# A change to a kernel

A Trainium2 kernel in raw Bass. Each change is traced through the code before it is run; then its result is given, and at the end why.

## The inputs

From the reference program:

~~~python
D_MODEL = 1024
BATCH = 1
SEQ = 2048
DEPTH = 1
D_MIX = D_MODEL
HG_HEADS = 4
HG_DK = 128
HG_DV = 128
HG_WIDTH = HG_HEADS * HG_DV
HG_CHUNK = 64
AT_HEADS = 8
AT_HEAD_DIM = 64
AT_WIDTH = AT_HEADS * AT_HEAD_DIM
DILATED_PATTERNS = ((128, 1), (512, 4), (2048, 16))
ATT_BLOCK = 128
ROPE_THETA = 10000.0
NORM_EPS = 1e-6
IN_SPLITS = (HG_HEADS * HG_DK, HG_HEADS * HG_DK, HG_WIDTH, HG_WIDTH,
             AT_WIDTH, AT_WIDTH, AT_WIDTH, AT_WIDTH)
IN_COLS = sum(IN_SPLITS)
kernel_name = "hgrn2_dilated_attn_parallel_hybrid"
_drawn_inputs = setup_inputs
def setup_inputs(seed: int = 0) -> dict:
    key = jax.random.key(seed)
    ks = jax.random.split(key, 8)
    x = jax.random.normal(ks[0], (BATCH, SEQ, D_MODEL), jnp.float32)
    norm_w = 1.0 + 0.02 * jax.random.normal(ks[1], (DEPTH, D_MODEL), jnp.float32)
    w_in = jax.random.normal(ks[2], (DEPTH, D_MODEL, IN_COLS), jnp.float32) * D_MODEL ** -0.5
    hgrn_lb_logits = 0.5 * jax.random.normal(ks[3], (DEPTH + 1, HG_HEADS * HG_DK), jnp.float32)
    hg_norm_w = 1.0 + 0.02 * jax.random.normal(ks[4], (DEPTH, HG_HEADS * HG_DV), jnp.float32)
    w_out = jax.random.normal(ks[5], (DEPTH, D_MIX, D_MODEL), jnp.float32) * D_MIX ** -0.5
    final_norm_w = 1.0 + 0.02 * jax.random.normal(ks[6], (D_MODEL,), jnp.float32)
    return {"x": x, "norm_w": norm_w, "w_in": w_in, "hgrn_lb_logits": hgrn_lb_logits,
            "hg_norm_w": hg_norm_w, "w_out": w_out, "final_norm_w": final_norm_w}
def setup_inputs(seed=0):
    import zlib
    import numpy as np
    out = dict(_drawn_inputs(seed))
    spreads = {}
    factors = {'norm_w': 4.613, 'hgrn_lb_logits': 2.71, 'hg_norm_w': 7.514, 'final_norm_w': 2.738}
    for name, (base, spread) in spreads.items():
        noise = np.random.default_rng([zlib.crc32(name.encode()), seed]).standard_normal(out[name].shape)
        drawn = base * np.exp(spread * noise) if base else spread * noise
        out[name] = __import__('jax').numpy.asarray(drawn.astype(out[name].dtype))
    for name, factor in factors.items():
        out[name] = (out[name] * factor).astype(out[name].dtype)
    return out
~~~

## The kernel

This version passes the check below. Parts that the changes do not touch are left out, as marked.

~~~python
import itertools
from contextlib import ExitStack
import numpy as np
import concourse.bass as bass
from concourse import mybir
F32 = mybir.dt.float32
F32R = mybir.dt.float32r
I32 = mybir.dt.int32
ALU = mybir.AluOpType
ACT = mybir.ActivationFunctionType
P = 128
SEQ, D = 2048, 1024
KT_N = D // P
TILES = SEQ // P
HG_UNITS, AT_UNITS = 4, 4
DENSE = HG_UNITS
AT_BLOCKS = AT_UNITS * 4
AT_TILES = AT_UNITS * 16
HG_PIECES = 4 * (2 * HG_UNITS + 3)
GC = 256
PIECES = 4
X_SLOTS = 4
Q_SLOTS = 3
NEAR_SLOTS = 3
FAR_SLOTS = 6
AT_SLOTS = 3
MX_SLOTS = 4
BLOCKS = 4
BT = SEQ // BLOCKS
CH = BT // P
HD = 64
EPS = 1e-6
PARTS = 8
LEVELS = 5
MASKED = -1e30
ONE = 1
HG_STEPS = ([("P", 0), ("K", 0), ("L", 0), ("P", 1)] + [("T", t) for t in range(5)]
            + [("M", 0), ("K", 1), ("L", 1), ("P", 2), ("O", 0), ("T", 5), ("T", 6)]
            + [("M", 1), ("Z", 0), ("K", 2), ("L", 2), ("P", 3), ("O", 1), ("T", 7), ("T", 8)]
            + [("M", 2), ("Z", 1), ("K", 3), ("L", 3), ("T", 9), ("O", 2)] + [("T", t) for t in range(10, 15)]
            + [("M", 3), ("Z", 2), ("T", 15), ("O", 3), ("Z", 3)])
SPLIT_AT = {"prologue": (1, 4, 7, 10), "hgrn": (8, 10, 11, 13)}
def tiles_before(kind, b):
    return sum(k == "T" for k, _ in HG_STEPS[:HG_STEPS.index((kind, b))])
def odd_before(kind, b):
    return tiles_before(kind, b) // 2 * 2
def blocks_before(kind, tile):
    return sum(k == kind for k, _ in HG_STEPS[:HG_STEPS.index(("T", tile))])
def filler_parts():
    groups = []
    for n in range(AT_BLOCKS):
        if n + 1 < AT_BLOCKS:
            groups += [("A", n + 1), ("B", n + 1)]
        groups.append(("Z", n))
    return [(kind, n, part) for kind, n in groups for part in range(PARTS)]
def filler_bank(kind, n):
    if n == 0 and kind != "Z":
        return 0 if kind == "A" else 7
    index = 3 * n + {"A": -1, "B": 0, "Z": 4}[kind]
    return 7 if index % 2 else 0
def far_slot(tile, kk):
    n = tile // CH
    full, g = n // BLOCKS, n % BLOCKS
    return full * CH * 10 + CH * (g * (g + 1) // 2) + (tile % CH) * (g + 1) + kk
def far_runs(tile):
    runs, kk, many = [], 0, tile // CH % BLOCKS + 1
    while kk < many:
        run = min(many - kk, FAR_SLOTS - far_slot(tile, kk) % FAR_SLOTS)
        runs.append((kk, run))
        kk += run
    return runs
def far_loads(tile):
    return sum(len(far_runs(z)) for z in range(tile % 2, tile + 1, 2))
def build(nc, x, w_groups, w_units, w_out, norm_w, gate_g, lb_logits, final_w, rope, near_mask, far_mask, tri_masks, out):
    vg_dram = nc.dram_tensor("values_gates", (HG_UNITS, SEQ, GC), F32, kind="Internal").ap()
    v_dram = nc.dram_tensor("values", (2, SEQ, GC), F32, kind="Internal").ap()
    mixed_dram = nc.dram_tensor("mixed", (SEQ, D // 2), F32, kind="Internal").ap()
    at_dram = nc.dram_tensor("attended", (D // 2, SEQ), F32, kind="Internal").ap()
    wt_dram = nc.dram_tensor("mix_weights", (AT_BLOCKS, 2, 2, BT), F32, kind="Internal").ap()
    stat_dram = nc.dram_tensor("far_stats", (AT_BLOCKS, BT * 4), F32, kind="Internal").ap()
    with ExitStack() as ctx:
        BASE = 1152
        def at(name, start, shape, dt=F32):
            return nc.alloc_sbuf_tensor_at(name, [P] + list(shape), dt, offset=BASE + 4 * start)
        def sem(name):
            return ctx.enter_context(nc.semaphore(name))
        bank = [ctx.enter_context(nc.psum_tensor(f"bank{i}", [P, 512], F32)) for i in range(8)]
        U_HI, U_LO, W_AT, STAGE, IDENT, SG, VG, ROOM_AT, NW = 0, 16384, 32768, 40960, 41984, 42112, 42368, 42880, 57040
        ROOM = NW - ROOM_AT
        u_hi = at("u_hi", U_HI, [KT_N, SEQ], F32R)
        u_lo = at("u_lo", U_LO, [KT_N, SEQ], F32R)
        w_hi = [at(f"w_hi{s}", W_AT + 4096 * s, [KT_N, GC], F32R) for s in range(2)]
        w_lo = [at(f"w_lo{s}", W_AT + 4096 * s + 2048, [KT_N, GC], F32R) for s in range(2)]
        stage = [at(f"stage{s}", STAGE + 512 * s, [2, GC]) for s in range(2)]
        ident = at("ident", IDENT, [P])
        vg_tile = [at(f"vg_tile{s}", VG + GC * s, [GC]) for s in range(2)]
        sg_tile = [at(f"sg_tile{s}", SG + P * s, [P]) for s in range(2)]
        nw = at("nw", NW, [KT_N])
        room = at("room", ROOM_AT, [ROOM])
        class Room:
            def __init__(self):
                self.at = 0
            def take(self, *shape):
                n = int(np.prod(shape))
                a = room[:, self.at:self.at + n]
                self.at += n
                assert self.at <= ROOM, self.at
                if len(shape) == 2:
                    a = a.rearrange("p (a b) -> p a b", a=shape[0])
                elif len(shape) == 3:
                    a = a.rearrange("p (a b c) -> p a b c", a=shape[0], b=shape[1])
                return a
        r = Room()
        tri = r.take(3 * P).bitcast(I32).rearrange("p (m t) -> p m t", m=3)
        lb_all, omlb_all = r.take(HG_UNITS), r.take(HG_UNITS)
        lb, omlb = r.take(1), r.take(1)
        lb_in, lb_tmp = r.take(2, HG_UNITS), r.take(HG_UNITS)
        half_neg = r.take(16)
        g_all = r.take(HG_UNITS + 1, P)
        g_cur = r.take(P)
        qb, kb, fb, Ab, Rb, Vb = (r.take(BT) for _ in range(6))
        sgq, osq = r.take(BT), r.take(BT)
        base_k, base_q, lev8, lev16, lev32, lev64 = (r.take(BT) for _ in range(6))
        q_in = r.take(BT)
        st = r.take(CH, P)
        k_tok = r.take(CH, P)
        states = [r.take(CH, P) for _ in range(2)]
        tot = {h: r.take(BT // h) for h in (8, 16, 32, 64, 128)}
        vg_blk = [r.take(CH, GC) for _ in range(2)]
        ms_o, rs_o = r.take(CH), r.take(CH)
        p = Room()
        p.at = r.at - 2 * CH * GC - 2 * CH
        xt = [p.take(D) for _ in range(2)]
        p2 = Room()
        p2.at = (3 * P + 2 * HG_UNITS + 2 + 3 * HG_UNITS + 16 + (HG_UNITS + 1) * P + P)
        xn = [p2.take(D) for _ in range(2)]
        xsq = p2.take(D)
        un = [p2.take(KT_N, P) for _ in range(2)]
        xt += [p2.take(D) for _ in range(2)]
        ss, rstd = p2.take(TILES), p2.take(TILES)
        z_hi = at("z_hi", W_AT, [KT_N, P], F32R)
        z_lo = at("z_lo", W_AT + 1024, [KT_N, P], F32R)
        pT = [at(f"pT{s}", W_AT + 2048 + 512 * s, [4, P]) for s in range(3)]
        p_near = at("p_near", W_AT + 2048 + 1536, [2, 2 * P])
        near_m = at("near_m", SG, [2 * P])
        o_nf = at("o_nf", VG, [2, BT])
        spot = [VG + 2 * BT]
        def take(name, shape, dt=F32):
            where = spot[0]
            spot[0] += int(np.prod(shape))
            assert spot[0] <= NW, spot[0]
            return at(name, where, shape, dt), where
        ks = [take(f"ks{h}", [SEQ], F32R)[0] for h in range(2)]
        qd = [take(f"qd{s}", [2, BT], F32R)[0] for s in range(Q_SLOTS)]
        t1, t1_at = take("t1", [BT])
        r1, _ = take("r1", [BT])
        t2, t2_at = take("t2", [BT])
        t3, _ = take("t3", [BT])
        turned = [at("turned0", t1_at, [2, BT], F32R), at("turned1", t2_at, [2, BT], F32R)]
        tab, tab_at = take("tab", [2, BT])
        wide = at("wide", tab_at, [2, BT])
        far_v, _ = take("far_v", [FAR_SLOTS, P])
        near_v, _ = take("near_v", [NEAR_SLOTS, P])
        p_far, _ = take("p_far", [2, BT])
        far_m, _ = take("far_m", [BT])
        gate, _ = take("gate", [BT])
        st_near = [take(f"st_near{s}", [CH, 4])[0] for s in range(2)]
        st_far = [take(f"st_far{s}", [CH, 4])[0] for s in range(2)]
        st_farn = [take(f"st_farn{s}", [CH, 4])[0] for s in range(2)]
        top, ea, eb, den, tsum = (take(s, [CH, 2])[0] for s in ("top", "ea", "eb", "den", "tsum"))
        w16, _ = take("w16", [2, 2, CH])
        wo_hi = [at(f"wo_hi{s}", U_HI + 4096 * s, [KT_N, 512], F32R) for s in range(2)]
        wo_lo = [at(f"wo_lo{s}", U_HI + 8192 + 4096 * s, [KT_N, 512], F32R) for s in range(2)]
        wo_raw = [at(f"wo_raw{s}", U_HI + 8192 + 4096 * s, [KT_N, 512]) for s in range(2)]
        spot2 = [U_LO]
        def late(name, shape, dt=F32):
            where = spot2[0]
            spot2[0] += int(np.prod(shape))
            assert spot2[0] <= W_AT, spot2[0]
            return at(name, where, shape, dt)
        mT_hi = [late(f"mT_hi{s}", [KT_N, P], F32R) for s in range(2)]
        mT_lo = [late(f"mT_lo{s}", [KT_N, P], F32R) for s in range(2)]
        at_in = [late(f"at_in{s}", [4, P]) for s in range(AT_SLOTS)]
        mx = [late(f"mx{s}", [D // 2]) for s in range(MX_SLOTS)]
        xr = [late(f"xr{s}", [D]) for s in range(MX_SLOTS)]
        hh = [late(f"hh{s}", [D]) for s in range(2)]
# ... lines 187 to 211 left out
        mask_landed, s_ready, s_taken = sem("mask_landed"), sem("s_ready"), sem("s_taken")
        e_done, pt_mm, pt_near_far1 = sem("e_done"), sem("pt_mm"), sem("pt_near_far1")
        pt_far0, pv_mm, o_read = sem("pt_far0"), sem("pv_mm"), sem("o_read")
        nv_landed = [sem(f"nv_landed{s}") for s in range(NEAR_SLOTS)]
        fv_landed = [sem(f"fv_landed{s}") for s in range(2)]
# ... lines 217 to 236 left out
        AHEAD = 12
        def fillers(tile, first, many):
            at_ = AHEAD + 6 * tile + first
            return fill[at_:at_ + many]
        def dst_of(piece):
# ... lines 242 to 255 left out
        def gather_keys(queue, n, heads=(0, 1)):
            cols = slice((n % BLOCKS) * BT, (n % BLOCKS + 1) * BT)
            for h in heads:
                for z in range(2):
                    queue.dma_start(ks[h][64 * z:64 * z + 64, cols].bitcast(F32),
                                    turned[z][64 + 32 * h:96 + 32 * h, :, :].bitcast(F32)).then_inc(ks_landed, 16)
        def vz_bank(t, beside):
            return {"prologue": (bank[7], bank[0]), "hgrn": (bank[7], bank[4]), "dense": (bank[1], bank[2])}[beside][t % 2]
        def unit_pieces(v):
            first = HG_PIECES + 2 + 6 * (v - 1)
            return range(first, first + 6)
# ... lines 267 to 269 left out
        def _(sp):
            def after(semaphore, value):
                sp.wait_ge(semaphore, value)
                if not isinstance(value, int):
                    sp.sem_inc(passed_sp, 1)
            def load_piece(n, i):
                if not (isinstance(n, int) and 4 * n + i < 2):
                    after(lo_done, n * 4 + (i - 1))
                sp.dma_start(stage[i % 2][:, :, :],
                             w_groups[bass.ds(n, 1), :, 2 * i:2 * i + 2, :].rearrange("a p k c -> (a p) k c"))\
                    .then_inc(w_landed[i % 2], 16)
            def phase1_store(U, t, values=False):
                if values:
                    after(sig_done, U * 16 + (t + 1))
                    sp.dma_start(v_dram[U - HG_UNITS, t * P:(t + 1) * P, :], vg_tile[t % 2][:, :]).then_inc(vg_stored[t % 2], 16)
                    return
                after(gated, U * 16 + (t + 1))
                sp.dma_start(vg_dram[bass.ds(U, 1), t * P:(t + 1) * P, :].rearrange("a t c -> (a t) c"),
                             vg_tile[t % 2][:, :]).then_inc(vg_stored[t % 2], 16)
# ... lines 289 to 292 left out
            def load_x(t):
                sp.dma_start(xt[t % X_SLOTS], x[t * P:(t + 1) * P, :]).then_inc(x_landed[t % X_SLOTS], 16)
# ... lines 295 to 314 left out
                def load_vg(b):
                    if b == 0:
                        after(vg_stored[0], u * 128 + 128)
                        after(vg_stored[1], u * 128 + 128)
                    after(out_stored[b % 2], u * 32 + (16 * (b // 2) + ONE))
                    src = vg_dram[bass.ds(u, 1), b * BT:(b + 1) * BT, :]
                    sp.dma_start(vg_blk[b % 2], src.rearrange("a (c t) n -> (a t) c n", c=CH))\
                        .then_inc(vg_loaded[b % 2], 16)
# ... lines 323 to 345 left out
            def load_mixed(t):
                sp.dma_start(mx[t % MX_SLOTS][:, :], mixed_dram[t * P:(t + 1) * P, :]).then_inc(mx_landed[t % MX_SLOTS], 16)
            def load_residual(t):
                sp.dma_start(xr[t % MX_SLOTS][:, :], x[t * P:(t + 1) * P, :]).then_inc(xr_landed[t % MX_SLOTS], 16)
            def load_attended(t):
                sp.dma_start(at_in[t % AT_SLOTS][:, :, :],
                             at_dram.rearrange("(k p) s -> p k s", k=4)[:, :, t * P:(t + 1) * P]).then_inc(at_landed[t % AT_SLOTS], 16)
            def store_output(n):
                v, b = divmod(n, BLOCKS)
                sp.dma_start(at_dram[v * P:(v + 1) * P, b * BT:(b + 1) * BT], wide[:, 0, :]).then_inc(comb_stored, 16)
            after(out_stored[0], HG_UNITS * 32 + ONE)
            after(out_stored[1], HG_UNITS * 32 + ONE)
            def load_table(n):
                sp.dma_start(tab[:, :, :], rope[n % BLOCKS]).then_inc(tab_landed, 16)
            def load_unit_piece(piece):
                v, rest = (0, 4 + piece - HG_PIECES) if piece < HG_PIECES + 2 else divmod(piece - HG_PIECES + 4, 6)
                after(lo_done, piece - 1)
                sp.dma_start(stage[piece % 2][:, :, :].rearrange("p a b -> p (a b)"), w_units[v, rest]).then_inc(w_landed[piece % 2], 16)
            def load_near(T):
                v, t = divmod(T, TILES)
                src = v_dram[v // 2, t * P:(t + 1) * P, (v % 2) * P:(v % 2 + 1) * P]
                sp.dma_start(near_v[:, T % NEAR_SLOTS, :], src.rearrange("(m c) n -> c m n", c=CH))\
                    .then_inc(nv_landed[T % NEAR_SLOTS], 16)
            def load_far(T):
                v, t = divmod(T, TILES)
                for kk, many in far_runs(T):
                    z = far_slot(T, kk) % FAR_SLOTS
                    src = v_dram[v // 2, kk * BT:(kk + many) * BT, (v % 2) * P:(v % 2 + 1) * P]
                    sp.dma_start(far_v[:, z:z + many, :], src.rearrange("(k m c) n -> c m k n", c=CH, m=P)[T % CH])\
                        .then_inc(fv_landed[T % 2], 16)
            def gather_queries(n, h):
                for z in range(2):
                    src = turned[z][32 * h:32 * h + 32, :, :].bitcast(F32).rearrange("p a b -> p (a b)")
                    sp.dma_start(qd[(2 * n + h) % Q_SLOTS][64 * z:64 * z + 64, :, :].bitcast(F32).rearrange("p a b -> p (a b)"),
                                 src[:, None, :].to_broadcast([32, 2, 2 * BT])).then_inc(qd_landed[h], 16)
# ... lines 381 to 400 left out
            def load_far_stats(n):
                after(stat_stored, 16 * (n + 1))
                if n >= 2:
                    after(wts_ready, n - 1)
                sp.dma_start(st_farn[n % 2][:, :, :],
                             stat_dram[n].rearrange("(c t w) -> t c w", c=CH, w=4)).then_inc(stat_landed, 16)
            def store_weights(n):
                after(wt_read, n + 1)
                sp.dma_start(wt_dram[n].rearrange("f h (c t) -> (f h c) t", c=CH), wide[0:16, 0, 0:P]).then_inc(wt_stored, 16)
            def widen_weights(n):
                after(wt_stored, 16 * (n + 1))
                for h in range(2):
                    sp.dma_start(wide[HD * h:HD * h + HD, :, :], wt_dram[n, :, h, :][None, :, :].to_broadcast([HD, 2, BT]))\
                        .then_inc(wide_landed, 16)
            def load_out_weights(j):
                rows = slice(2 * (j % 4), 2 * (j % 4) + 2)
                sp.dma_start(wo_raw[j // 4][:, rows, :], w_out[j // 4, :, rows, :]).then_inc(wo_landed[j], 16)
            for T in range(AT_TILES):
                n, i = divmod(T, CH)
                v, g = divmod(n, BLOCKS)
                if i == 0 and n >= 1:
                    load_far_stats(n - 1)
# ... lines 423 to 462 left out
                if i == 3:
                    after(e_done, 4 * T + 4)
                    sp.dma_start(stat_dram[n].rearrange("(i w) -> i w", i=P),
                                 st_far[n % 2][:, :, :].rearrange("p a b -> p (a b)")).then_inc(stat_stored, 16)
# ... lines 467 to 498 left out
            after(fin_stored[1], TILES // 2 * 16)
        @block.tensor
        def _(pe):
            def split_matmuls(dst, lhs_hi, lhs_lo, rhs_hi, rhs_lo, tiles=range(KT_N)):
                for k in tiles:
                    nc.tensor.matmul(dst, lhs_hi(k), rhs_hi(k), start=(k == 0), stop=False)
                    nc.tensor.matmul(dst, lhs_hi(k), rhs_lo(k), start=False, stop=False)
                    last = nc.tensor.matmul(dst, lhs_lo(k), rhs_hi(k), start=False, stop=(k == KT_N - 1))
                return last
            def phase1_tile(U, t, beside):
                if t == 0:
                    pe.wait_ge(lo_done, U * 8 + 4)
                if t >= 2:
                    pe.wait_ge(sig_done, U * 16 + (t - 1))
                if beside == "hgrn" and t % 2:
                    pe.wait_ge(kt_read, U * 4 + (blocks_before("M", t) - BLOCKS + ONE))
                sl = slice(t * P, (t + 1) * P)
                last = split_matmuls(vz_bank(t, beside)[:, 0:GC],
                                     lambda k: u_hi[:, k, sl], lambda k: u_lo[:, k, sl],
                                     lambda k: w_hi[0][:, k, :], lambda k: w_lo[0][:, k, :])
                last.then_inc(vz_ready, 1)
            pe.wait_ge(const_ready, 16 + 1)
            pe.sem_inc(lev_mm, LEVELS)
            def x_transposes(t):
                pe.wait_ge(xn_done, t + 1)
                if t >= 2:
                    pe.wait_ge(un_done, t - 1)
                for k in range(KT_N):
                    last = nc.tensor.transpose(bank[1 + 2 * (t % 2) + k // 4][:, (k % 4) * P:(k % 4 + 1) * P],
                                               xn[t % 2][:, k * P:(k + 1) * P], ident[:, :])
                last.then_inc(xT_done, 1)
            x_transposes(0)
# ... lines 531 to 537 left out
            def hg_unit(u):
                for kind, b in HG_STEPS:
# ... lines 540 to 551 left out
                    elif kind == "M":
# ... lines 553 to 555 left out
                        for c in range(CH):
                            last = nc.tensor.transpose(bank[4][:, c * P:(c + 1) * P], kb[:, c * P:(c + 1) * P], ident[:, :])
                        last.then_inc(kt_mm, 1)
                        for l, (ka, qa) in enumerate(level_ops):
                            pe.wait_ge(lev_read, u * (4 * LEVELS) + (b * LEVELS + l + 1))
                            for c in range(CH):
                                if 0 < l < LEVELS - 1:
                                    later = qa[:, c * P:(c + 1) * P].rearrange("p (n s h) -> p n s h", s=2, h=4 << l)[:, :, 1, :]
                                    last = nc.tensor.matmul(bank[2 + l % 2][:, c * P // 2:(c + 1) * P // 2],
                                                            ka[:, c * P:(c + 1) * P], later, start=True, stop=True)
                                elif l == 0:
                                    last = nc.tensor.matmul(bank[2 + l % 2][:, c * P:(c + 1) * P], ka[:, c * P:(c + 1) * P],
                                                            qa[:, c * P:(c + 1) * P], start=True, stop=True)
                                else:
                                    last = nc.tensor.matmul(bank[2 + l % 2][0:64, c * P + 64:(c + 1) * P],
                                                            ka[:, c * P:c * P + 64], qa[:, c * P + 64:(c + 1) * P],
                                                            start=True, stop=True)
# ... lines 573 to 576 left out
                        for c in range(CH):
                            last = nc.tensor.matmul(bank[5][:, c * P:(c + 1) * P], k_tok[:, c, :], vg_blk[b % 2][:, c, 0:P],
                                                    start=True, stop=True)
                        last.then_inc(u_mm, 1)
                    elif kind == "O":
# ... lines 582 to 584 left out
                        for c in range(CH):
                            nc.tensor.matmul(bank[6][:, c * P:(c + 1) * P], st[:, c, :], vg_blk[b % 2][:, c, 0:P],
                                             start=True, stop=False)
                            last = nc.tensor.matmul(bank[6][:, c * P:(c + 1) * P], q_in[:, c * P:(c + 1) * P],
                                                    states[b % 2][:, c, :], start=False, stop=True)
                        last.then_inc(o_mm, 1)
# ... lines 591 to 595 left out
            def filler_matmuls(kind, n, part):
                v, b = divmod(n, BLOCKS)
                bk = bank[filler_bank(kind, n)]
                if part == 0:
# ... lines 600 to 622 left out
                k = part
                yield nc.tensor.matmul(bk[:, :], wh[:, k, :], u_hi[:, k, sl], start=(k == 0), stop=False)
                yield nc.tensor.matmul(bk[:, :], wh[:, k, :], u_lo[:, k, sl], start=False, stop=False)
                last = nc.tensor.matmul(bk[:, :], wl[:, k, :], u_hi[:, k, sl], start=False, stop=(k == KT_N - 1))
                if k == KT_N - 1:
                    last.then_inc({"A": a_ready, "B": b_ready, "Z": z_ready}[kind], 1)
                yield last
            def filler(kind, n, part):
                for _ in filler_matmuls(kind, n, part):
                    pass
# ... lines 633 to 641 left out
                filler(kind, n, part)
            def key_tiles(h, T):
                v, t = divmod(T, TILES)
                own = ks[h][:, :]
                if t == 0:
                    return bass.AP(tensor=own.tensor, offset=own.offset, ap=[own.ap[0], [P, CH], [1, 32]])
                b, j = divmod(t - 1, CH)
                step = 32 if j < CH - 1 else BT - 96
                return bass.AP(tensor=own.tensor, offset=own.offset + b * BT + 32 * j, ap=[own.ap[0], [step, 2], [P, CH], [1, 32]])
            def scores(T, beside):
                n, j = divmod(T, CH)
                v, g = divmod(n, BLOCKS)
                lo = P if T % TILES == 0 else 0
                if j == 0:
                    pe.wait_ge(ks_landed, 64 * (n + 1))
                if T == 0:
                    pe.wait_ge(sig_done, (DENSE + 2) * 16)
                q = [qd[(2 * n + h) % Q_SLOTS] for h in range(2)]
                if T >= 1:
                    pe.wait_ge(s_taken, 4 * T - 2)
                for h in range(2):
                    if j == 0:
                        pe.wait_ge(qd_landed[h], 32 * (n + 1))
                    dst = bank[1][:, h * 2 * P + lo:(h + 1) * 2 * P]
                    for z in range(2):
                        last = nc.tensor.matmul(dst, q[h][:, z, j * P:(j + 1) * P], key_tiles(h, T), start=(z == 0), stop=(z == 1))
                last.then_inc(s_ready, 1)
                for h in range(2):
                    if T >= 1:
                        pe.wait_ge(s_taken, 4 * T - 1 + h)
                    keys = ks[h][:, :].rearrange("p (b c m) -> p c b m", b=BLOCKS, c=CH)[:, j, 0:g + 1, :]
                    for z in range(2):
                        last = nc.tensor.matmul(bank[2 + h][:, 0:P * (g + 1)], q[h][:, z, j::CH], keys, start=(z == 0), stop=(z == 1))
                        if z == 1:
                            last.then_inc(s_ready, 1)
                        next(beside, None)
                for _ in beside:
                    pass
            def turn_near_far0(T):
                g = T // CH % BLOCKS
                lo = 1 if T % TILES == 0 else 0
                pe.wait_ge(e_done, 4 * T + 2)
                pe.wait_ge(pt_near_far1, 2 * T)
                for h in range(2):
                    for kk in range(lo, 2):
                        last = nc.tensor.transpose(bank[4][:, (2 * h + kk) * P:(2 * h + kk + 1) * P],
                                                   p_near[:, h, kk * P:(kk + 1) * P], ident[:, :])
                last.then_inc(pt_mm, 1)
                pe.wait_ge(e_done, 4 * T + 3)
                pe.wait_ge(pt_far0, T)
                if T >= CH:
                    pe.wait_ge(wt_read, T // CH)
                for kk in range(g + 1):
                    last = nc.tensor.transpose(bank[5][:, kk * P:(kk + 1) * P], p_far[:, 0, kk * P:(kk + 1) * P], ident[:, :])
                last.then_inc(pt_mm, 1)
            def turn_far1(T):
                g = T // CH % BLOCKS
                pe.wait_ge(e_done, 4 * T + 4)
                pe.wait_ge(pt_near_far1, 2 * T + 1)
                for kk in range(g + 1):
                    last = nc.tensor.transpose(bank[4][:, kk * P:(kk + 1) * P], p_far[:, 1, kk * P:(kk + 1) * P], ident[:, :])
                last.then_inc(pt_mm, 1)
            def weigh(T):
                g = T // CH % BLOCKS
                lo = 1 if T % TILES == 0 else 0
                pe.wait_ge(o_read, T - 1 if T % CH == 1 else T)
                near_o, far_o = 2 * P * (T % 2), 2 * P * (T % 2) + P
                pe.wait_ge(pt_near_far1, 2 * T + 1)
                for kk in range(lo, 2):
                    s = T - 1 + kk
                    pe.wait_ge(nv_landed[s % NEAR_SLOTS], 16 * (s // NEAR_SLOTS + 1))
                for h in range(2):
                    hs = slice(HD * h, HD * h + HD)
                    for kk in range(lo, 2):
                        nc.tensor.matmul(bank[6][hs, near_o:near_o + P], near_v[:, (T - 1 + kk) % NEAR_SLOTS, hs], pT[0][:, 2 * h + kk, :],
                                         start=(kk == lo), stop=(kk == 1))
                pe.wait_ge(fv_landed[T % 2], 16 * far_loads(T))
                pe.wait_ge(pt_far0, T + 1)
                pe.wait_ge(pt_near_far1, 2 * T + 2)
                for h in range(2):
                    hs = slice(HD * h, HD * h + HD)
                    for kk in range(g + 1):
                        last = nc.tensor.matmul(bank[6][hs, far_o:far_o + P], far_v[:, far_slot(T, kk) % FAR_SLOTS, hs], pT[1 + h][:, kk, :],
                                                start=(kk == 0), stop=(kk == g))
                last.then_inc(pv_mm, 1)
            def turn_weights(n):
                pe.wait_ge(wts_ready, n + 1)
                pe.wait_ge(pt_far0, 4 * (n + 1))
                nc.tensor.matmul(bank[5][0:16, 0:P], w16[:, :, :, :].rearrange("p f h c -> p (f h c)"), ident[:, :],
                                 start=True, stop=True).then_inc(wt_mm, 1)
            for T in range(AT_TILES):
                scores(T, itertools.chain.from_iterable(filler_matmuls(*f) for f in fillers(T, 0, 2)))
                if T % CH == 1 and T > CH:
                    turn_weights(T // CH - 1)
                if T >= 1:
                    turn_near_far0(T - 1)
                for f in fillers(T, 2, 2):
                    filler(*f)
                if T >= 1:
                    turn_far1(T - 1)
                for f in fillers(T, 4, 2):
                    filler(*f)
                if T >= 1:
                    weigh(T - 1)
            turn_near_far0(AT_TILES - 1)
            turn_far1(AT_TILES - 1)
            weigh(AT_TILES - 1)
            def mixed_transposes(t):
                pe.wait_ge(mx_landed[t % MX_SLOTS], 16 * (t // MX_SLOTS + 1))
                if t >= 2:
                    pe.wait_ge(mlo_done, t - 1)
                for k in range(4):
                    last = nc.tensor.transpose(bank[1 + t % 2][:, k * P:(k + 1) * P], mx[t % MX_SLOTS][:, k * P:(k + 1) * P], ident[:, :])
                last.then_inc(mT_mm, 1)
            pe.wait_ge(s_taken, 4 * AT_TILES)
            pe.wait_ge(o_read, AT_TILES)
            pe.wait_ge(z_done, AT_BLOCKS)
            pe.wait_ge(b_read, AT_BLOCKS)
            mixed_transposes(0)
            for t in range(TILES):
                if t + 1 < TILES:
# ... lines 763 to 777 left out
        def _(act):
            def split_hi(n, i, slot):
                act.wait_ge(w_landed[i % 2], n * 32 + 16 * (i // 2 + 1))
                nc.scalar.copy(w_hi[slot][:, 2 * i:2 * i + 2, :], stage[i % 2][:, :, :]).then_inc(hi_done, 1)
            def split_unit_hi(piece):
                hi, _, raw = dst_of(piece)
                act.wait_ge(w_landed[piece % 2], 16 * (piece // 2 + 1))
                nc.scalar.copy(hi, raw).then_inc(hi_done, 1)
# ... lines 786 to 847 left out
                                                        ACT.Square, accum_out=ms_o[:, c:c + 1])
                        last.then_inc(osq_done, 1)
                    elif kind == "T":
                        phase1_tile(u + 1, b, "hgrn")
            with act.Fori(0, HG_UNITS - 1) as u:
                hg_unit(u)
            hg_unit(HG_UNITS - 1)
            def queries_keys_hi(n):
                act.wait_ge(roped, n + 1)
                act.wait_ge(k_second, n + 1)
                nc.scalar.copy(turned[0][:, 0, :], r1[:, :])
                nc.scalar.copy(turned[1][:, 0, :], t3[:, :]).then_inc(qk_hi, 1)
            act.wait_ge(vz_ready, (DENSE + 1) * 16)
            for i in range(4):
                split_hi(2 * DENSE + 2, i, 0)
            for t in range(TILES):
                phase1_tile(DENSE + 1, t, "dense")
                if t == 3:
                    queries_keys_hi(0)
            act.wait_ge(vz_ready, (DENSE + 2) * 16)
            split_unit_hi(HG_PIECES)
            split_unit_hi(HG_PIECES + 1)
            def exps(T, far):
                n, j = divmod(T, CH)
                g = n % BLOCKS
                lo = P if T % TILES == 0 else 0
                for h in range(2):
                    act.wait_ge(s_taken, 4 * T + 2 * far + h + 1)
                    buf = p_far[:, h, 0:P * (g + 1)] if far else p_near[:, h, lo:]
                    stt = (st_far if far else st_near)[n % 2]
                    nc.scalar.activation(buf, buf, ACT.Exp, scale=-1.0, bias=stt[:, j, h:h + 1],
                                         accum_out=stt[:, j, 2 + h:3 + h]).then_inc(e_done, 1)
            def take_near(T):
                act.wait_ge(pt_mm, 3 * T + 1)
                act.wait_ge(pv_mm, T)
                if T % TILES == 0:
                    nc.scalar.copy(pT[0][:, 1, :], bank[4][:, P:2 * P])
                    nc.scalar.copy(pT[0][:, 3, :], bank[4][:, 3 * P:4 * P]).then_inc(pt_near_far1, 1)
                else:
                    nc.scalar.copy(pT[0][:, :, :].rearrange("p a b -> p (a b)"), bank[4][:, :]).then_inc(pt_near_far1, 1)
            def take_far1(T):
                g = T // CH % BLOCKS
                act.wait_ge(pt_mm, 3 * T + 3)
                act.wait_ge(pv_mm, T)
                nc.scalar.copy(pT[2][:, 0:g + 1, :].rearrange("p a b -> p (a b)"), bank[4][:, 0:P * (g + 1)]).then_inc(pt_near_far1, 1)
            def take_output(T):
                n, j = divmod(T, CH)
                act.wait_ge(pv_mm, T + 2 if j == 0 else T + 1)
                if T == 0:
                    act.wait_ge(vg_stored[0], (DENSE + 2) * 128)
                    act.wait_ge(vg_stored[1], (DENSE + 2) * 128)
                act.wait_ge(weighed, 2 * n)
                half = 2 * P * (T % 2)
                nc.scalar.copy(o_nf[:, :, j * P:(j + 1) * P], bank[6][:, half:half + 2 * P].rearrange("p (f t) -> p f t", f=2)).then_inc(o_read, 1)
            def exp_differences(n):
                act.wait_ge(diff_done, n + 1)
                nc.scalar.activation(ea[:, :, :], ea[:, :, :], ACT.Exp)
                nc.scalar.activation(eb[:, :, :], eb[:, :, :], ACT.Exp).then_inc(exp_comb, 1)
            def out_weights_hi(j):
                act.wait_ge(wo_landed[j], 16)
                rows = slice(2 * (j % 4), 2 * (j % 4) + 2)
                nc.scalar.copy(wo_hi[j // 4][:, rows, :], wo_raw[j // 4][:, rows, :]).then_inc(wo_hi_done, 1)
            for T in range(AT_TILES + 1):
                n, i = divmod(T, CH)
                v, g = divmod(n, BLOCKS)
                if T >= 1:
                    take_near(T - 1)
                if T < AT_TILES:
                    exps(T, 0)
                if T >= 1:
                    take_far1(T - 1)
                if T < AT_TILES:
                    exps(T, 1)
                if i == 0 and 1 <= n < AT_BLOCKS:
                    exp_differences(n - 1)
                if i == 1 and n + 1 < AT_BLOCKS:
                    queries_keys_hi(n + 1)
                if i == 2:
                    act.wait_ge(z_ready, n + 1)
                    if n >= 1:
                        act.wait_ge(comb_done, n)
                    nc.scalar.activation(gate[:, :], bank[filler_bank("Z", n)][:, :], ACT.Tanh, scale=0.5).then_inc(th_done, 1)
                for z in {0: (T - 1,), 1: (), 2: (T - 2, T - 1), 3: (T - 1,)}[i]:
                    if z >= 0:
                        take_output(z)
# ... lines 933 to 965 left out
        def _(pool):
            def split_lo(n, i, slot):
                pool.wait_ge(hi_done, n * 4 + (i + 1))
                nc.gpsimd.tensor_tensor(w_lo[slot][:, 2 * i:2 * i + 2, :], stage[i % 2][:, :, :],
                                        w_hi[slot][:, 2 * i:2 * i + 2, :].bitcast(F32), ALU.subtract)\
                    .then_inc(lo_done, 1)
            def split_unit_lo(piece):
                hi, lo, raw = dst_of(piece)
                pool.wait_ge(hi_done, piece + 1)
                nc.gpsimd.tensor_tensor(lo, raw, hi.bitcast(F32), ALU.subtract).then_inc(lo_done, 1)
            def phase1_tile(U, t, beside):
                z = vg_tile[t % 2][:, P:GC]
                if not (isinstance(U, int) and U >= HG_UNITS):
                    pool.wait_ge(sig_done, U * 16 + (t + 1))
                    nc.gpsimd.tensor_tensor(z, z, sg_tile[t % 2][:, :], ALU.mult).then_inc(gate_done, 1)
                    pool.wait_ge(gate_done, U * 16 + (t + 1))
                    nc.gpsimd.tensor_tensor(z, z, g_cur, ALU.mult).then_inc(gated, 1)
                if t in SPLIT_AT[beside]:
                    split_lo(2 * U + 1, SPLIT_AT[beside].index(t), 1)
            nc.gpsimd.memset(ident[:, :], 0.0).then_inc(pool_step, 1)
            nc.gpsimd.memset(half_neg, -0.5).then_inc(pool_step, 1)
            pool.wait_ge(pool_step, 2)
            nc.gpsimd.affine_select(out=ident[:, :], in_=ident[:, :], compare_op=ALU.not_equal, fill=1.0,
                                    base=0, pattern=[[-1, P]], channel_multiplier=1).then_inc(const_ready, 1)
            own = 2
# ... lines 991 to 1044 left out
            def classes(ap):
                return ap.rearrange("p (m c) -> p c m", c=CH)
            def keys_first(n, pieces):
                pool.wait_ge(lo_done, pieces)
                if n >= 3:
                    pool.wait_ge(comb_done, n - 2)
                pool.wait_ge(sin_done, n + 1)
                nc.gpsimd.tensor_tensor(r1[64:128, :].rearrange("p (c m) -> p c m", c=CH), classes(t1[64:128, :]), classes(t3[64:128, :]),
                                        ALU.subtract).then_inc(k_first, 1)
            def keys_second(n):
                pool.wait_ge(b_read, n + 1)
                pool.wait_ge(k_first, n + 1)
                nc.gpsimd.tensor_tensor(t3[64:128, :].rearrange("p (c m) -> p c m", c=CH), classes(t1[64:128, :]), classes(t2[64:128, :]),
                                        ALU.add).then_inc(k_second, 1)
                pool.wait_ge(k_second, n + 1)
            def combine(n):
                pool.wait_ge(wide_landed, 32 * (n + 1))
                pool.wait_ge(o_read, 4 * (n + 1))
                nc.gpsimd.tensor_tensor(wide[:, 0, :], wide[:, 0, :], o_nf[:, 0, :], ALU.mult).then_inc(weighed, 1)
                far = wide[:, 1, :].rearrange("p (m c) -> p m c", c=CH)
                nc.gpsimd.tensor_tensor(far, far, o_nf[:, 1, :].rearrange("p (c m) -> p m c", c=CH), ALU.mult).then_inc(weighed, 1)
                pool.wait_ge(weighed, 2 * n + 2)
                nc.gpsimd.tensor_tensor(wide[:, 0, :], wide[:, 0, :], wide[:, 1, :], ALU.add).then_inc(comb_added, 1)
                pool.wait_ge(z_done, n + 1)
                pool.wait_ge(comb_added, n + 1)
                nc.gpsimd.tensor_tensor(wide[:, 0, :], wide[:, 0, :], gate[:, :], ALU.mult).then_inc(comb_done, 1)
# ... lines 1071 to 1075 left out
            def out_weights_lo(j):
                pool.wait_ge(wo_hi_done, j + 1)
                rows = slice(2 * (j % 4), 2 * (j % 4) + 2)
                nc.gpsimd.tensor_tensor(wo_lo[j // 4][:, rows, :], wo_raw[j // 4][:, rows, :], wo_hi[j // 4][:, rows, :].bitcast(F32),
                                        ALU.subtract).then_inc(wo_lo_pool, 1)
            for T in range(AT_TILES + 1):
                n, i = divmod(T, CH)
                v, g = divmod(n, BLOCKS)
                if v + 1 < AT_UNITS and (g, i) in ((2, 0), (2, 1), (3, 3)):
                    z = ((2, 0), (2, 1), (3, 3)).index((g, i))
# ... lines 1086 to 1109 left out
        def _(dve):
            count = [0]
            def tick(ins):
                count[0] += 1
                ins.then_inc(dve_step, 1)
                return count[0]
            def settle(upto=None):
                dve.wait_ge(dve_step, upto or count[0])
            def restart():
                settle()
                dve.sem_clear(dve_step)
                count[0] = 0
            def tt(dst, a_, b_, op=ALU.mult):
                return nc.vector.tensor_tensor(dst, a_, b_, op)
# ... lines 1124 to 1168 left out
            def halves(ap, h):
                v_ = ap.rearrange("p (n s h) -> p n s h", s=2, h=h)
                return v_[:, :, 0, :], v_[:, :, 1, :]
            def bc(t_ap, side, h):
                v_ = t_ap.rearrange("p (n s) -> p n s", s=2)[:, :, side]
                return v_[:, :, None].to_broadcast([P, v_.shape[1], h])
            restart()
            def hg_unit(u):
                for kind, b in HG_STEPS:
# ... lines 1178 to 1248 left out
                    elif kind == "M":
# ... lines 1250 to 1274 left out
                        for c in range(CH):
                            if b == BLOCKS - 1 and c == CH - 1:
                                continue
                            settle()
# ... lines 1279 to 1297 left out
            def classes(ap):
                return ap.rearrange("p (m c) -> p c m", c=CH)
            def rope_a(n):
                dve.wait_ge(a_ready, n + 1)
                dve.wait_ge(tab_landed, 16 * (n + 1))
                if n >= 1:
                    dve.wait_ge(ks_landed, 64 * n)
                    dve.wait_ge(qd_landed[0], 32 * n)
                    dve.wait_ge(qd_landed[1], 32 * n)
                bk = bank[filler_bank("A", n)][:, :]
                settle()
                tick(tt(t1[:, :], bk, tab[:, 0, :]))
                last = tt(t2[:, :], bk, tab[:, 1, :])
                last.then_inc(a_read, 1)
            def rope_first(n):
                dve.wait_ge(b_ready, n + 1)
                dve.wait_ge(a_read, n + 1)
                bk = bank[filler_bank("B", n)][:, :]
                tt(t3[:, :], bk, tab[:, 1, :]).then_inc(sin_done, 1)
                dve.wait_ge(sin_done, n + 1)
                tick(tt(r1[0:64, :], t1[0:64, :], t3[0:64, :], ALU.subtract))
            def rope_second(n):
                bk = bank[filler_bank("B", n)][:, :]
                dve.wait_ge(k_first, n + 1)
                settle()
                tt(t1[:, :], bk, tab[:, 0, :]).then_inc(b_read, 1)
                dve.wait_ge(b_read, n + 1)
                tt(t3[0:64, :], t1[0:64, :], t2[0:64, :], ALU.add).then_inc(roped, 1)
            def queries_keys_lo(n):
                dve.wait_ge(qk_hi, n + 1)
                tt(turned[0][:, 1, :], r1[:, :], turned[0][:, 0, :].bitcast(F32), ALU.subtract)
                tt(turned[1][:, 1, :], t3[:, :], turned[1][:, 0, :].bitcast(F32), ALU.subtract).then_inc(qk_lo, 1)
            def lows(T, far):
                n, j = divmod(T, CH)
                g = n % BLOCKS
                lo = P if T % TILES == 0 else 0
                for h in range(2):
                    dve.wait_ge(s_ready, 3 * T + 1 + (1 + h if far else 0))
                    if T >= 1:
                        dve.wait_ge(pt_mm, 3 * (T - 1) + (2 + h if far else 1))
                    if far:
                        src, msk, dst = bank[2 + h][:, 0:P * (g + 1)], far_m[:, BT - P * (g + 1):], p_far[:, h, 0:P * (g + 1)]
                    else:
                        src, msk, dst = bank[1][:, h * 2 * P + lo:(h + 1) * 2 * P], near_m[:, lo:], p_near[:, h, lo:]
                    stt = (st_far if far else st_near)[n % 2]
                    nc.vector.tensor_tensor_reduce(out=dst, in0=src, in1=msk, scale=1.0, scalar=3e38, op0=ALU.add, op1=ALU.min,
                                                   accum_out=stt[:, j, h:h + 1]).then_inc(s_taken, 1)
            def take_far0(T):
                g = T // CH % BLOCKS
                dve.wait_ge(pt_mm, 3 * T + 2)
                dve.wait_ge(pv_mm, T)
                nc.vector.tensor_copy(pT[1][:, 0:g + 1, :].rearrange("p a b -> p (a b)"), bank[5][:, 0:P * (g + 1)]).then_inc(pt_far0, 1)
            def differences(n):
                near, far = st_near[n % 2], st_farn[n % 2]
                dve.wait_ge(stat_landed, 16 * (n + 1))
                if n >= 1:
                    dve.wait_ge(wt_mm, n)
                settle()
                tick(tt(top[:, :, :], near[:, :, 0:2], far[:, :, 0:2], ALU.min))
                settle()
                tick(tt(ea[:, :, :], top[:, :, :], near[:, :, 0:2], ALU.subtract))
                tt(eb[:, :, :], top[:, :, :], far[:, :, 0:2], ALU.subtract).then_inc(diff_done, 1)
            def mix_weights(n):
                near, far = st_near[n % 2], st_farn[n % 2]
                dve.wait_ge(exp_comb, n + 1)
                tick(tt(den[:, :, :], ea[:, :, :], near[:, :, 2:4]))
                tick(tt(tsum[:, :, :], eb[:, :, :], far[:, :, 2:4]))
                settle()
                tick(tt(den[:, :, :], den[:, :, :], tsum[:, :, :], ALU.add))
                settle()
                tick(nc.vector.reciprocal(den[:, :, :], den[:, :, :]))
                settle()
                for f, w in enumerate((ea, eb)):
                    last = nc.vector.scalar_tensor_tensor(out=w16[:, f, :, :].rearrange("p h c -> p c h"), in0=w[:, :, :], scalar=0.5,
                                                          in1=den[:, :, :], op0=ALU.mult, op1=ALU.mult)
                last.then_inc(wts_ready, 1)
            def take_weights(n):
                dve.wait_ge(wt_mm, n + 1)
                if n >= 1:
                    dve.wait_ge(comb_stored, 16 * n)
                nc.vector.tensor_copy(wide[0:16, 0, 0:P], bank[5][0:16, 0:P]).then_inc(wt_read, 1)
            def out_weights_lo(j):
                dve.wait_ge(wo_hi_done, j + 1)
                rows = slice(2 * (j % 4), 2 * (j % 4) + 2)
                tt(wo_lo[j // 4][:, rows, :], wo_raw[j // 4][:, rows, :], wo_hi[j // 4][:, rows, :].bitcast(F32), ALU.subtract)\
                    .then_inc(wo_lo_dve, 1)
            rope_a(0)
            rope_first(0)
            rope_second(0)
            queries_keys_lo(0)
            dve.wait_ge(mask_landed, 32)
            dve.wait_ge(vz_ready, (DENSE + 2) * 16)
            for T in range(AT_TILES):
                n, i = divmod(T, CH)
                v, g = divmod(n, BLOCKS)
                if i == 0:
                    restart()
# ... lines 1395 to 1453 left out
def constants():
    half = HD // 2
    inv = (np.float32(1.0) / np.power(np.float32(10000.0), np.arange(half, dtype=np.float32) / np.float32(half))).astype(np.float32)
    ang = (np.arange(SEQ, dtype=np.float32)[:, None] * inv[None, :]).astype(np.float32)
    rope = np.stack([np.cos(ang), np.sin(ang)], 0).astype(np.float32).reshape(2, BLOCKS, BT, half).transpose(1, 3, 0, 2)
    rope = np.concatenate([rope * np.float32(s) for s in (-(HD ** -0.5), -(HD ** -0.5), 1.0, 1.0)], 1)
    qi = np.arange(P)[:, None]
# ... lines 1461 to 1473 left out
def kernel(x, norm_w, w_in, hgrn_lb_logits, hg_norm_w, w_out, final_norm_w):
    import concourse.bacc as bacc
    from concourse.bass_utils import run_bass_kernel_spmd
    def tiles_of(w):
        return w.reshape(KT_N, P, GC).transpose(1, 0, 2)
# ... lines 1479 to 1508 left out
    args = [nc.dram_tensor(k, a.shape, mybir.dt.from_np(a.dtype), kind="ExternalInput").ap() for k, a in arrays.items()]
    out = nc.dram_tensor("out_0", (SEQ, D), F32, kind="ExternalOutput").ap()
# ... lines 1511 to 1514 left out
~~~

## The check

Each version is built for the chip and then run in the instruction-level simulator with its race detector on. The run must end, and the outputs must be finite and agree with the reference within bounds. A version can fail by a data race, a semaphore race, a deadlock, NaN or inf, wrong values, a read of memory that it has not written, or a refusal by the build. The simulator fills memory that was never written with NaN and refuses most reads of bytes that still belong to an earlier tile.

## Change 1, to the kernel above

~~~diff
--- before.py
+++ after.py
@@ -71,6 +71,10 @@
     return runs
 def far_loads(tile):
     return sum(len(far_runs(z)) for z in range(tile % 2, tile + 1, 2))
+def shares_bank(tile):
+    return tile // CH % BLOCKS < 2
+def act_turns(tile):
+    return sum(1 if shares_bank(t) else 2 for t in range(tile))
 def build(nc, x, w_groups, w_units, w_out, norm_w, gate_g, lb_logits, final_w, rope, near_mask, far_mask, tri_masks, out):
     vg_dram = nc.dram_tensor("values_gates", (HG_UNITS, SEQ, GC), F32, kind="Internal").ap()
     v_dram = nc.dram_tensor("values", (2, SEQ, GC), F32, kind="Internal").ap()
@@ -141,6 +145,7 @@
         z_hi = at("z_hi", W_AT, [KT_N, P], F32R)
         z_lo = at("z_lo", W_AT + 1024, [KT_N, P], F32R)
         pT = [at(f"pT{s}", W_AT + 2048 + 512 * s, [4, P]) for s in range(3)]
+        pT_far = at("pT_far", W_AT + 2048 + 512, [2, 4 * P])
         p_near = at("p_near", W_AT + 2048 + 1536, [2, 2 * P])
         near_m = at("near_m", SG, [2 * P])
         o_nf = at("o_nf", VG, [2, BT])
@@ -681,7 +686,7 @@
                 g = T // CH % BLOCKS
                 lo = 1 if T % TILES == 0 else 0
                 pe.wait_ge(e_done, 4 * T + 2)
-                pe.wait_ge(pt_near_far1, 2 * T)
+                pe.wait_ge(pt_near_far1, act_turns(T))
                 for h in range(2):
                     for kk in range(lo, 2):
                         last = nc.tensor.transpose(bank[4][:, (2 * h + kk) * P:(2 * h + kk + 1) * P],
@@ -694,10 +699,18 @@
                 for kk in range(g + 1):
                     last = nc.tensor.transpose(bank[5][:, kk * P:(kk + 1) * P], p_far[:, 0, kk * P:(kk + 1) * P], ident[:, :])
                 last.then_inc(pt_mm, 1)
+                if shares_bank(T):
+                    pe.wait_ge(e_done, 4 * T + 4)
+                    for kk in range(g + 1):
+                        last = nc.tensor.transpose(bank[5][:, 2 * P + kk * P:2 * P + (kk + 1) * P], p_far[:, 1, kk * P:(kk + 1) * P],
+                                                   ident[:, :])
+                    last.then_inc(pt_mm, 1)
             def turn_far1(T):
                 g = T // CH % BLOCKS
+                if shares_bank(T):
+                    return
                 pe.wait_ge(e_done, 4 * T + 4)
-                pe.wait_ge(pt_near_far1, 2 * T + 1)
+                pe.wait_ge(pt_near_far1, act_turns(T) + 1)
                 for kk in range(g + 1):
                     last = nc.tensor.transpose(bank[4][:, kk * P:(kk + 1) * P], p_far[:, 1, kk * P:(kk + 1) * P], ident[:, :])
                 last.then_inc(pt_mm, 1)
@@ -706,7 +719,7 @@
                 lo = 1 if T % TILES == 0 else 0
                 pe.wait_ge(o_read, T - 1 if T % CH == 1 else T)
                 near_o, far_o = 2 * P * (T % 2), 2 * P * (T % 2) + P
-                pe.wait_ge(pt_near_far1, 2 * T + 1)
+                pe.wait_ge(pt_near_far1, act_turns(T) + 1)
                 for kk in range(lo, 2):
                     s = T - 1 + kk
                     pe.wait_ge(nv_landed[s % NEAR_SLOTS], 16 * (s // NEAR_SLOTS + 1))
@@ -717,7 +730,7 @@
                                          start=(kk == lo), stop=(kk == 1))
                 pe.wait_ge(fv_landed[T % 2], 16 * far_loads(T))
                 pe.wait_ge(pt_far0, T + 1)
-                pe.wait_ge(pt_near_far1, 2 * T + 2)
+                pe.wait_ge(pt_near_far1, act_turns(T + 1))
                 for h in range(2):
                     hs = slice(HD * h, HD * h + HD)
                     for kk in range(g + 1):
@@ -887,6 +900,8 @@
                     nc.scalar.copy(pT[0][:, :, :].rearrange("p a b -> p (a b)"), bank[4][:, :]).then_inc(pt_near_far1, 1)
             def take_far1(T):
                 g = T // CH % BLOCKS
+                if shares_bank(T):
+                    return
                 act.wait_ge(pt_mm, 3 * T + 3)
                 act.wait_ge(pv_mm, T)
                 nc.scalar.copy(pT[2][:, 0:g + 1, :].rearrange("p a b -> p (a b)"), bank[4][:, 0:P * (g + 1)]).then_inc(pt_near_far1, 1)
@@ -1344,8 +1359,12 @@
                                                    accum_out=stt[:, j, h:h + 1]).then_inc(s_taken, 1)
             def take_far0(T):
                 g = T // CH % BLOCKS
-                dve.wait_ge(pt_mm, 3 * T + 2)
+                dve.wait_ge(pt_mm, 3 * T + (3 if shares_bank(T) else 2))
                 dve.wait_ge(pv_mm, T)
+                if shares_bank(T):
+                    nc.vector.tensor_copy(pT_far[:, :, 0:P * (g + 1)],
+                                          bank[5][:, :].rearrange("p (h k) -> p h k", h=2)[:, :, 0:P * (g + 1)]).then_inc(pt_far0, 1)
+                    return
                 nc.vector.tensor_copy(pT[1][:, 0:g + 1, :].rearrange("p a b -> p (a b)"), bank[5][:, 0:P * (g + 1)]).then_inc(pt_far0, 1)
             def differences(n):
                 near, far = st_near[n % 2], st_farn[n % 2]
~~~

### Trace

1. The diff by hunk.
   - New helpers: `shares_bank(tile)` is true for g = 0 or 1, and `act_turns(tile)` is a running sum of 1 or 2 per tile.
   - `pT_far`: a new SBUF name at `W_AT + 2048 + 512`, shape [2, 512].
   - `turn_near_far0`: its bank 4 wait becomes `act_turns(T)`. For shared tiles the far transposes of head 1 go to bank 5 from column 256, after `e_done` 4T+4, with a third `pt_mm` increment.
   - `turn_far1`: returns for shared tiles, and otherwise waits `act_turns(T) + 1`.
   - `weigh`: its waits become `act_turns(T) + 1` and `act_turns(T + 1)`.
   - `take_far1` (Scalar): returns for shared tiles.
   - `take_far0` (Vector): for shared tiles it waits `pt_mm` 3T+3 and copies both heads from bank 5 into `pT_far`.

2. Does `pT_far` name the bytes that `weigh` reads? `pT[s]` starts at W_AT+2048+512s with 512 words, so `pT[1]` covers offsets 512 to 1023 and `pT[2]` covers 1024 to 1535. `pT_far[:, 0, :]` is 512 to 1023 and `pT_far[:, 1, :]` is 1024 to 1535. `p_near` begins at 1536. Thus `pT_far[:, h, kk*P:...]` is exactly `pT[1 + h][:, kk, :]`, and no additional space is taken.

3. Do the bank 5 columns fit? For g=0, head 0 uses columns 0..127 and head 1 uses 256..383. For g=1 they use 0..255 and 256..511, which fills the 2 KiB bank exactly. For g=2 or 3, `shares_bank` is false. The Vector source splits 512 columns as h=2, k=256 and takes 0:128 or 0:256. Its destination is [P, 2, 128] or [P, 2, 256], the same shape. The copy has one fp32 PSUM input and an SBUF output, legal on Vector.

4. Are the `pt_near_far1` values right? Scalar increments once in `take_near` and once more in `take_far1` when unshared.
   - Tiles 0..7 give one each and tiles 8..15 two each, so `act_turns(8)` is 8 and `act_turns(16)` is 24.
   - At T=0 the near write waits 0, and `weigh(0)` waits 1 and then 1.
   - At T=8 the near write waits 8, `turn_far1` waits 9, and `weigh` ends at 10.
   - At T=16 the near write waits 24, after tile 15's second increment.
   - At T=63, `act_turns(63)` is 94. The far turn waits 95 and the final `weigh` waits 96, the total Scalar reaches.
   All increments come from Scalar in its program order, so no other increment can meet these waits. Whether left-out lines also wait on this semaphore is not visible.

5. Are the `pt_mm` counts still 3 per tile in the same meaning? A shared tile gives near, far0 and far1, all in `turn_near_far0`. An unshared tile gives the third in `turn_far1`. Hence `lows` of T+1 with far head 1 waits 3T+3, which follows the read of `p_far[:, 1]`. Head 0 waits 3T+2 and near waits 3T+1. `take_near(T)` at 3T+1 still means the near transposes.

6. Can PE stop on the new `pe.wait_ge(e_done, 4 * T + 4)`? For tile T it is reached in loop trip T+1, after `scores(T+1)`.
   - That function's last head waits `s_taken` at 4(T+1)-1+1 = 4T+4, so all `lows` of tile T have already finished.
   - Scalar's trip T runs `take_near(T-1)`, `exps(T, 0)`, `take_far1(T-1)`, `exps(T, 1)`. The turns of T-1 were issued in PE trip T, before this point.
   - The tail of Scalar trip T-1 needs at most `pv_mm` T-1, from `weigh(T-2)` in PE trip T-1. For i=2, `take_output` of a j=0 tile asks tile+2, again the trip number.
   - `exp_differences` comes after `exps(T, 1)` in its trip, so it cannot delay this increment.
   For tile 7 the previous tile is shared, and for tile 16 the previous tile 15 is unshared. In the latter case `take_far1(15)` waits `pt_mm` 48, issued in PE trip 16, before PE trip 17 reaches the new wait. No cycle appears.

7. Can Vector stop at `pt_mm` 3T+3? Its loop body is left out. The old `take_far0(T)` waited on a turn placed after `scores(T+1)`, which itself needs all `lows(T)`. In the passing kernel the copy therefore must follow `lows(T, far)`. The third increment now needs only `e_done` 4T+4, which step 6 reaches from completed `lows` and Scalar's earlier work. It does not need the copy it gates.

8. Could Vector read bank 5 while PE writes the second half? The threshold 3T+3 is attached to the last head 1 transpose. The Trainium skill's page on TensorE says matmuls complete in program order, so the head 0 transposes are complete too. The next bank 5 turn waits `pt_far0` T+1, after Vector's copy. With T=4 the turn additionally waits `wt_read` 1, and `turn_weights(0)` precedes it in trip 5 with `pt_far0` 4. The new head 1 writes lie behind those same waits, keeping banks apart as the skill's PSUM page requires.

9. Is bank 4 safe with the far turn removed? After a shared tile T, near T+1 waits `act_turns(T + 1)`, exactly Scalar's near copy of T. After an unshared tile it includes the far1 copy. In an unshared tile, far1 waits its own near copy. Scalar's read is always closed before PE rewrites the bank.

10. Who orders the changing writers of `pT[2]`? Shared T: Vector waits `pv_mm` T, so `weigh(T-1)` has read it. That `weigh` itself waited `act_turns(T)`, covering a Scalar write at T-1, as at 15 to 16. Unshared T: Scalar waits `pv_mm` T, and `weigh(T-1)` waited `pt_far0` T, covering Vector's write at 7 to 8. Both directions are closed through PE.

11. Is the first Vector write into that storage safe? The bytes once belonged to `w_lo[0]`. Before the loop Vector has `dve.wait_ge(vz_ready, (DENSE + 2) * 16)`, after the last phase 1 matmul, and `take_far0(0)` also waits `pt_mm` 3. The exact `dst_of` addresses are left out, but the region was already live as `pT[2]` from tile 0.

12. Does `weigh` read written data? For g=0 it reads kk=0, and for g=1 kk=0 and 1, exactly the copied ranges. It waits `pt_far0` T+1, raised by the combined copy. Stale columns left from g=3 are not read. The transposes write separate columns and accumulate nothing, so clearing `has_written` bits loses no partial sum. `turn_weights` reuses columns 0..127 with `start=True` after the copy.

13. No fault has appeared. The riskiest new access is Vector's write of the `pT[2]` bytes, previously Scalar's only. It is closed by `dve.wait_ge(pv_mm, T)` before it and `pe.wait_ge(pt_far0, T + 1)` after it. The remaining risk is an unseen `pt_near_far1` wait with an old count. The forecast is a pass.

Verdict before the run: it passes the check (chance of passing: 91 in 100).

### Result

The version read memory that it had not written, or went out of bounds.

~~~text
RuntimeError: Attempt to read data for sbuf tensor pT1_67 (id: 24) accessed memory that's potentially conflicting with
  - pT_far_69 (line 88, 
~~~

## Trying a fix

The message refuses a read through `pT1_67`, id 24, because its bytes are held by `pT_far_69`, the name to which line 88 belongs; the text is cut there. The change made `take_far0` write shared tiles through `pT_far`, while `weigh` still reads `pT[1 + h][:, kk, :]`. `pT[1]` begins at `W_AT + 2048 + 512`, exactly where `pT_far` begins, so the address arithmetic agrees but the allocations are different tensors. Tile 0 is shared, so its first far matmul already meets this, and `pT[2]` would meet it for head 1. Writer and reader need one tensor. Renaming only the read in `weigh` would reverse the fault at unshared tiles, where `take_far0` and `take_far1` write `pT[1]` and `pT[2]`. Making both list entries views of `pT_far` mends every printed use.

~~~diff
--- before.py
+++ after.py
@@ -145,6 +145,6 @@
         z_hi = at("z_hi", W_AT, [KT_N, P], F32R)
         z_lo = at("z_lo", W_AT + 1024, [KT_N, P], F32R)
-        pT = [at(f"pT{s}", W_AT + 2048 + 512 * s, [4, P]) for s in range(3)]
         pT_far = at("pT_far", W_AT + 2048 + 512, [2, 4 * P])
+        pT = [at("pT0", W_AT + 2048, [4, P])] + [pT_far[:, h, :].rearrange("p (a b) -> p a b", a=4) for h in range(2)]
         p_near = at("p_near", W_AT + 2048 + 1536, [2, 2 * P])
         near_m = at("near_m", SG, [2 * P])
~~~

Both far writers and `weigh` now go through the allocation `pT_far`, so no second name claims those bytes. Addresses, shapes, counts and total space stay the same: 1024 words from offset 512 up to `p_near` at 1536. The new risk is small: `pT[1]` and `pT[2]` become access patterns that are sliced and rearranged again, as the views from `Room.take` already are. A synchronisation fault hidden behind the first refusal remains possible, though the printed waits close both directions. Chance of passing: 88 in 100.

The patched version passed the check.

The run confirms that one allocation behind both names settles the refusal; it was not on a chip. The patch only quiets the check: bytes, instructions and waits stay as before, and the change is kept whole. The forecast's "no second name claims those bytes" is false: `w_lo[0]` starts at `W_AT + 2048` and spans them too, though phase 1 has finished with it. Copying each head through `pT[1]` and `pT[2]` could also have served, with one copy more.

## Why change 1 failed

The deciding rule is that the simulator refuses most reads made through one SBUF name when another allocation over the same bytes has since written them, the reads of `weigh`'s matmuls among them. It is inferred from the message and from the repair that passed.

In the passing kernel, `take_far0` wrote and `weigh` read `pT[1]`, and `take_far1` wrote and `weigh` read `pT[2]`, one name each.

Only the checker objects. The Trainium skill's SBUF page describes an operand as a start address with steps and counts, without a name, and `pt_far0` orders the write before the read.

The trace in hindsight. Step 2 went wrong. It asked "Does `pT_far` name the bytes that `weigh` reads?" and closed on "is exactly `pT[1 + h][:, kk, :]`". The address sums are right, but it assumed that equal addresses make two allocations interchangeable.

Step 12 repeated the assumption: "exactly the copied ranges" compares column ranges and never the name written with the name read. Step 13 then called Vector's write of those bytes closed by `pv_mm` and `pt_far0`, which settle only the order.

Two separate `at(...)` calls, a write through `pT_far` and an unchanged read through `pT[1 + h]` were all printed. The check's text says that most reads of bytes still belonging to an earlier tile are refused, which should have prompted the name comparison.

Step 7 said the third increment "needs only `e_done` 4T+4"; in PE order it also follows the waits on `pt_near_far1`, `pt_far0` and, from tile 4, `wt_read`. The old copy's second increment already followed those waits, so its conclusion stands. Step 6 was also too narrow in saying that the tail of Scalar's previous trip "needs at most `pv_mm` T-1": depending on the trip, that tail also waits on, among others, `diff_done`, `roped`, `k_second`, `z_ready`, `comb_done` and `weighed`. The patched version keeps all these waits and its run ended, so no deadlock follows. The semaphore counts in steps 4 and 5 recount correctly.

To carry over. When a change adds a second fixed-address allocation over a live buffer, pair every write with its next read by allocation name as well as by bytes. This simulator refuses most reads through either name after a write through the other, even when addresses and waits are right.
